# A change to a kernel

A Trainium2 kernel in Tile. Each change is traced through the code before it is run; then its result is given, and at the end why.

## The inputs

From the reference program:

~~~python
D_MODEL = 1024
BATCH = 1
SEQ = 512
DEPTH = 1
HEAD_DIM = 64
N_HEADS_A = 8
N_KV_A = 2
GQA_GROUP = N_HEADS_A // N_KV_A
N_HEADS_B = 8
WIDTH_A = N_HEADS_A * HEAD_DIM
WIDTH_B = N_HEADS_B * HEAD_DIM
KV_WIDTH_A = N_KV_A * HEAD_DIM
IN_WIDTH = WIDTH_A + 2 * KV_WIDTH_A + 3 * WIDTH_B
D_FF = 2816
CONV_WIDTH = 3
GRID_W = 64
ROPE_THETA = 10000.0
ROPE_AXIS_DIM = HEAD_DIM // 2
Q_BLOCK = 128
DIL_BLOCK = 64
DILATED_PATTERNS = ((128, 1), (512, 4), (2048, 16))
NORM_EPS = 1e-6
NEG_INF = -1e30
CTX_LEN = 256
EPS = 1e-6
MIX_WIDTH = D_MODEL
SSD_INNER = MIX_WIDTH // 2
SSD_HEAD_DIM = 64
SSD_HEADS = SSD_INNER // SSD_HEAD_DIM
SSD_GROUPS = 2
SSD_HEADS_PER_GROUP = SSD_HEADS // SSD_GROUPS
SSD_STATE = 128
CONV_WIDTH_2 = 5
CONV_DIM = SSD_INNER + 2 * SSD_GROUPS * SSD_STATE
CHUNK = 128
DT_MIN = 0.001
DT_MAX = 0.1
ATTN_WIDTH = MIX_WIDTH - SSD_INNER
ATTN_Q_HEADS = ATTN_WIDTH // HEAD_DIM
ATTN_KV_HEADS = 2
Q_PER_KV = ATTN_Q_HEADS // ATTN_KV_HEADS
WINDOW = 128
TOP_K = 2
def setup_inputs(seed=0):
    out = dict(first_inputs(seed))
    for name, value in second_inputs(seed + 1).items():
        if name != "x":
            out[name + "_2"] = value
    return out
def setup_inputs(seed=0):
    import zlib
    import numpy as np
    out = dict(_drawn_inputs(seed))
    spreads = {}
    factors = {'conv_b': 4.175,
     'ctx_2': 4.016,
     'b_ada_2': 3.927,
     'norm1_2': 8.0,
     'conv_b_2': 8.0,
     'd_skip_2': 200.0,
     'ssd_norm_2': 8.0,
     'attn_sinks_2': 8.0,
     'norm2_2': 7.364,
     'b_group_2': 8.0,
     'b_expert_2': 8.0,
     'norm_final_2': 23.6}
    for name, (base, spread) in spreads.items():
        noise = np.random.default_rng([zlib.crc32(name.encode()), seed]).standard_normal(out[name].shape)
        drawn = base * np.exp(spread * noise) if base else spread * noise
        out[name] = jnp.asarray(drawn.astype(out[name].dtype))
    for name, factor in factors.items():
        out[name] = (out[name] * factor).astype(out[name].dtype)
    return out
~~~

## The kernel

This version passes the check below. Parts that the changes do not touch are left out, as marked.

~~~python
from contextlib import ExitStack
import numpy as np
import concourse.bass as bass
import concourse.tile as tile
from concourse import mybir
from concourse.bass import ds
# ... lines 7 to 12 stand in the diff
PSUM = bass.MemoryType.PSUM
P = 128
T = 512
D = 1024
NT = T // P
# ... lines 18 to 21 left out
NCTX = 256
# ... lines 23 to 25 left out
NEG = -1e30
def _tables():
# ... lines 28 to 47 left out
    mask2 = np.where(dist <= 128, 0.0, NEG)
    iota256 = np.broadcast_to(np.arange(256)[None], (P, 256))
    slot = np.arange(16)[None] * P + p
    parts = {
        "ident": (p == j), "triF": (p <= j), "triB": (p >= j), "triS": (p < j), "triG": (p > j),
        "ones": np.ones((P, P)), "ca": tok(ca), "sa": tok(sa), "cb": tok(cb), "sb": tok(sb),
        "mask2": mask2, "iota256": iota256, "slot": slot,
# ... lines 55 to 58 left out
    off, at = {}, 0
# ... lines 60 to 65 left out
    bias = []
# ... lines 67 to 78 left out
    off, at = {}, 0
# ... lines 80 to 84 left out
_ROFF, _NR = _offsets(_ROW)
def _layout(i):
# ... lines 87 to 90 left out
    r = {"x": a["x"][0], "ctx": a["ctx_2"][0], "const": _CONST, "bias": _BIAS}
# ... lines 92 to 99 left out
    z, xbc, dt, q, k, v = np.split(w, np.cumsum([512, 1024, 16, 512, 128]), axis=1)
# ... lines 101 to 117 left out
    r["vec"] = np.concatenate([vec[n] for n, _ in _VEC], 1)
    b = a["b_ada_2"][0]
    row = {"qag": a["qa_norm_g"][_PERM], "kag": a["ka_norm_g"][_PERM], "dtb": a["dt_bias_2"].reshape(-1),
           "alog": a["a_log_2"].reshape(-1), "dskip": a["d_skip_2"].reshape(-1), "sink": a["attn_sinks_2"].reshape(-1),
           "rb": np.concatenate([a["b_group_2"][0], a["b_expert_2"][0]]),
# ... lines 123 to 128 stand in the diff
        self.dbg = dbg or {}
        self.n = 0
    def dump(self, name, ap):
        if name in self.dbg:
            self.nc.gpsimd.dma_start(self.dbg[name], ap)
    def name(self, s):
        self.n += 1
# ... lines 136 to 143 stand in the diff
    def v(self, name, i=None, n=1):
        o, w = _VOFF[name]
        return self.vec[:, o:o + w] if i is None else self.vec[:, o + i:o + i + n]
    def open_wp(self, es, wbufs, hbufs, **kw):
        self.wbufs, self.hbufs = wbufs, hbufs
        self.wp = self.pool(es, self.name("wp"), **kw)
    def evac(self, i):
        return False
    def wsplit(self, src, n):
        nc = self.nc
        raw = self.wp.tile([P, 1088], F32, tag="wraw", bufs=self.wbufs, name=self.name("wraw"))
        nc.sync.dma_start(raw[:, :n], src)
        h = self.wp.tile([P, 1088], F32R, tag="wh", bufs=self.hbufs, name=self.name("wh"))
        l = self.wp.tile([P, 1088], F32R, tag="wl", bufs=self.hbufs, name=self.name("wl"))
        nc.scalar.activation(h[:, :n], raw[:, :n], AF.Copy)
        nc.vector.tensor_tensor(l[:, :n], raw[:, :n], h[:, :n], ALU.subtract)
        return h, l
    def wraw(self, src, n):
        raw = self.wp.tile([P, 1088], F32, tag="wraw", bufs=self.wbufs, name=self.name("wraw"))
        self.nc.sync.dma_start(raw[:, :n], src)
        return raw
    def mm3(self, ps, lh, ll, rh, rl, first, last):
        mm = self.nc.tensor.matmul
        mm(ps, lh, rh, start=first, stop=False, skip_group_check=True)
        mm(ps, lh, rl, start=False, stop=False, skip_group_check=True)
        mm(ps, ll, rh, start=False, stop=last, skip_group_check=True)
    def rstd(self, ss, scale, n, pool):
        nc = self.nc
        v = pool.tile([P, 16], F32, tag="rs_v", bufs=3, name=self.name("rsv"))
        nc.vector.tensor_scalar(v[:, :n], ss, scale, EPS, op0=ALU.mult, op1=ALU.add)
# ... lines 174 to 176 left out
    def rownorm(self, xt, pool, junk):
        nc = self.nc
        ss = pool.tile([P, 16], F32, tag="rs_s", bufs=6, name=self.name("rss"))
        nc.scalar.activation(junk, xt, AF.Square, accum_out=ss[:, :1])
        return self.rstd(ss[:, :1], 1.0 / D, 1, pool)
    def rope(self, out, xin, cos, sin, nt, nh, pool):
# ... lines 183 to 186 left out
        for t in range(nt):
# ... lines 188 to 191 left out
            nc.vector.tensor_tensor(a1, xi, cos[:, t, None, :].to_broadcast([P, nh, 64]), ALU.mult)
            nc.gpsimd.tensor_tensor(a2[:, :, :32], xi[:, :, 32:], sin[:, t, None, :32].to_broadcast([P, nh, 32]), ALU.mult)
            nc.gpsimd.tensor_tensor(a2[:, :, 32:], xi[:, :, :32], sin[:, t, None, 32:].to_broadcast([P, nh, 32]), ALU.mult)
            nc.vector.tensor_tensor(out[:, t], a1, a2, ALU.add)
    def headnorm(self, out, psv, nt, nh, pool):
# ... lines 197 to 202 left out
        nc.vector.reduce_sum(out=ss[:, :g], in_=sq[:, :g * 64].rearrange("p (g d) -> p g d", d=64), axis=AX.X)
        r = self.rstd(ss[:, :g], 1.0 / 64, g, pool)
        for t in range(nt):
            nc.vector.tensor_tensor(out[:, t], psv[:, t], r[:, t * nh:(t + 1) * nh, None].to_broadcast([P, nh, 64]), ALU.mult)
    def transT(self, tok, c0, nt=NT, tag="tp"):
        ps = self.ps(tag)
        for t in range(nt):
            self.nc.tensor.transpose(ps[:, t * P:(t + 1) * P], tok[:, t, c0:c0 + P], self.c("ident"))
        return ps
    def stack(self, st, ps, e, n, scale):
        nc = self.nc
        src = ps[64 * e:64 * e + 64, :n]
        if isinstance(scale, float):
            nc.scalar.activation(st[0:64, :n], src, AF.Copy, scale=scale)
            s2 = scale
        else:
            nc.scalar.activation(st[0:64, :n], src, AF.Copy, scale=scale[64 * e:64 * e + 64])
            s2 = scale[0:64]
        nc.vector.scalar_tensor_tensor(st[64:128, :n], src, s2, st[0:64, :n], op0=ALU.mult, op1=ALU.subtract)
    def swap(self, st2, st, n):
        self.nc.gpsimd.tensor_copy(st2[0:64, :n], st[64:128, :n])
        self.nc.gpsimd.tensor_copy(st2[64:128, :n], st[0:64, :n])
# ... lines 225 to 231 stand in the diff
        nconst = _CONST.shape[1]
        self.const = cp.tile([P, nconst], F32, name="const")
        self.vec = cp.tile([P, _NV], F32, name="vec")
        self.row = cp.tile([P, _NR - 3 * D], F32, name="row")
        self.mhalf = cp.tile([P, 16], F32, name="mhalf")
# ... lines 237 to 240 left out
        self.qbg8 = cp.tile([P, 1], F32, name="qbg8")
    def setup2(self, pool):
# ... lines 243 to 246 left out
        nc.scalar.dma_start(self.row, A["row"][:, :_NR - 3 * D].to_broadcast([P, _NR - 3 * D]))
        for i, g in ((0, "qag"), (2, "kag")):
            o, _ = _ROFF[g]
# ... lines 250 to 252 left out
            nc.vector.tensor_tensor(self.tabs[:, i], ca, gr[:, None, :].to_broadcast([P, NT, 64]), ALU.mult)
            nc.vector.tensor_tensor(self.tabs[:, i + 1, :, :32], sa[:, :, :32], gr[:, None, 32:].to_broadcast([P, NT, 32]), ALU.mult)
            nc.vector.tensor_tensor(self.tabs[:, i + 1, :, 32:], sa[:, :, 32:], gr[:, None, :32].to_broadcast([P, NT, 32]), ALU.mult)
        nc.vector.tensor_scalar(self.tabs[:, 0:2], self.tabs[:, 0:2], 0.125, None, op0=ALU.mult)
        nc.vector.tensor_scalar(self.qbg8, self.v("qbg"), 0.125, None, op0=ALU.mult)
    def norm_transpose(self, src, nt, tp, H, L, scale, bias=None, F=None):
        nc = self.nc
        xn = []
        for t in range(nt):
# ... lines 262 to 264 left out
            xn.append(xh)
        w = nt * P
        for k in range(NK):
            ps = self.ps("tp")
            for t in range(nt):
                nc.tensor.transpose(ps[:, t * P:(t + 1) * P], xn[t][:, k * P:(k + 1) * P], self.c("ident"))
            if F is not None:
                nc.scalar.activation(F[:, k, :w], ps[:, :w], AF.Identity, scale=scale(k), bias=bias(k))
            elif bias is None:
                nc.scalar.activation(H[:, k, :w], ps[:, :w], AF.Copy, scale=scale(k))
                nc.vector.scalar_tensor_tensor(L[:, k, :w], ps[:, :w], scale(k), H[:, k, :w], op0=ALU.mult, op1=ALU.subtract)
# ... lines 276 to 295 left out
    def softmax(self, S_ps, pool, bias=None):
        nc = self.nc
        nm = pool.tile([P, 4], F32, tag="nm", bufs=4, name=self.name("nm"))
        pt = pool.tile([P, 512], F32, tag="pt", bufs=3, name=self.name("pt"))
# ... lines 300 to 306 left out
        nc.scalar.activation(pt, src, AF.Exp, bias=nm[:, 0:1], accum_out=nm[:, 2:3])
# ... lines 308 to 311 left out
        ps = self.ps("tp")
        for k in range(4):
            self.nc.tensor.transpose(ps[:, k * P:(k + 1) * P], pt[:, k * P:(k + 1) * P], self.c("ident"))
# ... lines 315 to 318 left out
    def attention(self, pool, getq, getk, getv, mH, mL, gain, bias=None):
# ... lines 320 to 323 left out
        for pr in range(4):
            qs, ks, bt = nxt
            o = self.ps("o")
            for qt in range(NT):
                if qt == 1 and pr < 3:
                    nxt = prep(pr + 1)
                PTs = []
                for e in range(2):
                    S = self.ps("s")
                    nc.tensor.matmul(S, qs[e][:, qt * P:(qt + 1) * P], ks[e][0], start=True, stop=False)
                    nc.tensor.matmul(S, qs[e][:, qt * P:(qt + 1) * P], ks[e][1], start=False, stop=True)
                    pt = self.softmax(S, pool, bt[e][:, 384 - P * qt:896 - P * qt] if bias else None)
                    PT = pool.tile([P, 512], F32, tag="PT", bufs=5, name=self.name("PT"))
# ... lines 337 to 366 left out
    def block1_attention(self, es):
# ... lines 368 to 373 left out
        with ExitStack() as e1:
# ... lines 375 to 389 left out
            st = self.pool(es, "st1")
# ... lines 391 to 422 left out
            kS = []
# ... lines 424 to 435 left out
                        a = st.tile([P, 512], F32R, tag="qs", bufs=4, name=self.name("qs"))
# ... lines 437 to 456 left out
        def bias(h):
            b = st.tile([P, 896], F32, tag="bias", bufs=4, name=self.name("bias"))
# ... lines 459 to 473 left out
    def ffn(self, es):
# ... lines 475 to 482 left out
        tp = self.pool(es, "fft")
        for lo, hi in ((0, 6), (6, 12), (12, 17), (17, 22)):
            gH, gL = [], []
            for i in range(lo, hi):
                uu = []
                for g in range(2):
# ... lines 489 to 497 left out
                    nc.scalar.activation(u, ps, AF.Identity, scale=cw[1], bias=self.v("cb", ch))
# ... lines 499 to 502 left out
                    uu.append(u)
# ... lines 504 to 506 left out
                nc.scalar.activation(h, uu[0], AF.Copy)
                nc.gpsimd.tensor_tensor(l, uu[0], h, op=ALU.subtract)
                gH.append(h)
                gL.append(l)
            nk = hi - lo
            for c in range(2):
                pss = [self.ps(g) for g in ("s", "s", "tp", "tp")]
                for k0 in range(0, nk, 2):
                    m = min(2, nk - k0)
                    wh, wl = [x[:, :m * 512].rearrange("p (k n) -> p k n", k=m) for x in self.wsplit(A["wd"][c][:, lo + k0:lo + k0 + m, :], m * 512)]
                    for t in range(NT):
                        for k in range(m):
                            kk = k0 + k
                            self.mm3(pss[t], gH[kk][:, t * P:(t + 1) * P], gL[kk][:, t * P:(t + 1) * P], wh[:, k, :], wl[:, k, :], kk == 0, kk == nk - 1)
# ... lines 521 to 524 left out
    def open2(self, es, es2):
        cp = self.cp2 = self.pool(es, "cp2", side="right")
        self.modT = cp.tile([P, 48, 2], F32, name="modT")
        self.g1b = cp.tile([P, D], F32, name="g1b")
        self.g2b = cp.tile([P, D], F32, name="g2b")
        self.aff = [cp.tile([P, 8], F32, name=f"aff{i}") for i in range(3)]
# ... lines 531 to 536 stand in the diff
        self.v2 = kv.tile([P, 6, P], F32, name="v2")
    def open_ctx(self, es):
        self.ap = self.pool(es, "adap", side="right")
        self.cA = self.pool(es, "ctxA", side="right")
        self.ces = es
# ... lines 542 to 545 left out
    def ada(self):
        nc, A, tp = self.nc, self.A, self.ap
        for t, n in ((self.g1b, "bg1"), (self.g2b, "bg2")):
            o, w = _ROFF[n]
            nc.scalar.dma_start(t, A["row"][:, o:o + w].to_broadcast([P, w]))
        nc.vector.tensor_scalar(self.cwh[:, :40], self.v("cw2"), 0.5, None, op0=ALU.mult)
# ... lines 552 to 557 stand in the diff
        nc.vector.scalar_tensor_tensor(sc, th, 1.0, self.v("cc"), op0=ALU.add, op1=ALU.mult)
        nc.vector.tensor_scalar(sc, sc, 0.5, None, op0=ALU.mult)
        s3 = sc.rearrange("p (k c) -> p k c", c=2)
        for r in range(3):
# ... lines 562 to 570 left out
            for j in range(4):
                nc.scalar.activation(mr[32 * j:32 * j + 2, :], ps[32 * j:32 * j + 2, :], AF.Copy)
            pt = self.ps("o")
            for b in range(4):
                nc.tensor.transpose(pt[:, b * P:(b + 1) * P], mr[:, b * P:(b + 1) * P], self.c("ident"))
            m = self.modT[:, r * 16:(r + 1) * 16, :]
            nc.vector.tensor_copy(m.rearrange("p (j b) c -> p b j c", j=4), pt.rearrange("p (b j q) -> p b j q", b=4, q=32)[:, :, :, :2])
            nc.vector.tensor_tensor(m, m, self.v("bada")[:, r * 16:(r + 1) * 16, None].to_broadcast([P, 16, 2]), ALU.add)
            if r > 0:
                g, j0 = (self.g1b, 0) if r == 1 else (self.g2b, 2)
                for j in range(2):
                    pb = self.ps("o")
                    q = 32 * (j0 + j)
                    nc.tensor.matmul(pb, self.c("ident")[:, q:q + 1].to_broadcast([P, P]), mr, start=True, stop=True)
                    o = g[:, j * 512:(j + 1) * 512]
                    nc.vector.tensor_tensor(o, pb, o, ALU.add)
            for i, (rr, blk, col, g) in enumerate(((0, 8, 0, "n1"), (0, 8, 1, "n1"), (2, 32, 0, "n2"))):
                if rr == r:
                    nc.vector.scalar_tensor_tensor(self.aff[i], self.modT[:, blk:blk + 8, col], 1.0, self.v(g), op0=ALU.add, op1=ALU.mult)
# ... lines 590 to 592 left out
    def rw(self, name):
        o, w = _ROFF[name]
        return self.row[:, o:o + w]
    def conv5(self, out, ps, ct, n, pool):
# ... lines 597 to 600 left out
        nc.scalar.activation(t[:, :n], ps, AF.Identity, scale=w(2), bias=self.cwh[:, 40 + ct:41 + ct])
# ... lines 602 to 609 left out
        k = [pool.tile([P, 64], F32, tag=f"sp{i}", bufs=1, name=self.name("sp"))[:, :n] for i in range(4)]
        e, s, s2, p = k
        nc.vector.scalar_tensor_tensor(e, z, -1.0, z, op0=ALU.mult, op1=ALU.max)
        nc.scalar.activation(e, e, AF.Exp, scale=-1.0)
# ... lines 614 to 623 left out
    def tok_layout(self, xsT, BT, xs_tok, B_tok, nch, tag="tp"):
# ... lines 625 to 628 left out
                nc.tensor.transpose(ps[:, i * P:(i + 1) * P], xsT[i][:, c * P:(c + 1) * P], self.c("ident"))
# ... lines 630 to 634 left out
                    nc.tensor.transpose(ps[:, (2 * c + g) * P:(2 * c + g + 1) * P], BT[:, g, (c0 + c) * P:(c0 + c + 1) * P], self.c("ident"))
            nc.vector.tensor_copy(B_tok[:, c0:c0 + 2, :].rearrange("p c n -> p (c n)"), ps)
    def decays(self, dt, nch, cp, tp, tag="tp"):
        nc = self.nc
        n = nch * 8
        nc.vector.tensor_tensor(dt, dt, self.rw("dtb")[:, None, :].to_broadcast([P, nch, 16]), ALU.add)
        self.softplus(dt.rearrange("p c h -> p (c h)"), nch * 16, tp)
        mk = lambda s: cp.tile([P, 2, nch, 8], F32, name=self.name(s))
        a, acs, eacs, etot, dec = mk("a"), mk("acs"), mk("eacs"), mk("etot"), mk("dec")
        eA = self.expA.rearrange("p (d h) -> p d h", d=2)
        dt4 = dt.rearrange("p c (d h) -> p d c h", d=2)
        for d in range(2):
            nc.vector.scalar_tensor_tensor(a[:, d], dt4[:, d], -1.0, eA[:, d, None, :].to_broadcast([P, nch, 8]), op0=ALU.mult, op1=ALU.mult)
        ps = self.ps(tag)
        af = a.rearrange("p d c h -> p d (c h)")
        nc.tensor.matmul(ps[:, 0:n], self.c("triF"), af[:, 0], start=True, stop=True)
        nc.tensor.matmul(ps[:, n:2 * n], self.c("triB"), af[:, 1], start=True, stop=True)
        nc.tensor.matmul(ps[:, 2 * n:4 * n], self.c("ones"), a.rearrange("p d c h -> p (d c h)"), start=True, stop=True)
        nc.tensor.matmul(ps[:, 4 * n:5 * n], self.c("triG"), af[:, 0], start=True, stop=True)
        nc.tensor.matmul(ps[:, 5 * n:6 * n], self.c("triS"), af[:, 1], start=True, stop=True)
        fl = lambda x: x.rearrange("p d c h -> p (d c h)")
        nc.vector.tensor_copy(fl(acs), ps[:, :2 * n])
        nc.scalar.activation(fl(eacs), fl(acs), AF.Exp)
        nc.scalar.activation(fl(etot), ps[:, 2 * n:4 * n], AF.Exp)
        nc.scalar.activation(fl(dec), ps[:, 4 * n:6 * n], AF.Exp)
        for d in range(2):
            nc.vector.tensor_tensor(dec[:, d], dec[:, d], dt4[:, d], ALU.mult)
        return a, acs, eacs, etot, dec
    def state(self, xs_tok, B_tok, dec, d, c, tp, tag="s"):
# ... lines 664 to 667 left out
        ps = self.ps(tag)
# ... lines 669 to 676 left out
    def context(self):
        nc, A, tp = self.nc, self.A, self.cA
        xsT = [tp.tile([P, NCTX], F32, name=f"cxs{i}") for i in range(4)]
        BT = tp.tile([P, 2, NCTX], F32, name="cBT")
        dt = tp.tile([P, 2, 16], F32, name="cdt")
        kt = tp.tile([P, 2, P], F32, name="ckt")
        with ExitStack() as e1:
# ... lines 684 to 701 left out
                            nc.tensor.transpose(ps[:, (2 * j + t) * P:(2 * j + t + 1) * P], xc[:, t, (k0 + j) * P:(k0 + j + 1) * P], self.c("ident"))
# ... lines 703 to 705 left out
            with ExitStack() as e2:
                t2 = self.pool(e2, "ctxv", side="right")
                for c in range(3):
                    ps = self.ps("o")
                    for half in range(2):
                        w = self.craw(A["w2"][c][:, 4 * half:4 * half + 4, :], 1024)[:, :1024].rearrange("p (k n) -> p k n", k=4)
                        for i in range(2):
                            for k in range(4):
                                kk = 4 * half + k
                                nc.tensor.matmul(ps[:, i * NCTX:(i + 1) * NCTX], w[:, k, i * P:(i + 1) * P], hcT[:, kk, :],
                                                 start=kk == 0 and i == 0, stop=kk == NK - 1, skip_group_check=True)
                    for i in range(2):
                        ct = 2 * c + i
                        self.conv5(xsT[ct] if ct < 4 else BT[:, ct - 4, :], ps[:, i * NCTX:(i + 1) * NCTX], ct, NCTX, t2)
                ws = [self.craw(A["w2k"][:, 4 * half:4 * half + 4, :], 1088).rearrange("p (k n) -> p k n", k=4) for half in range(2)]
                for t in range(2):
# ... lines 722 to 724 left out
                    nc.scalar.activation(kt[:, t, :], ps[:, :P], AF.Copy)
                    nc.scalar.activation(self.v2[:, 4 + t, :], ps[:, P:2 * P], AF.Copy)
                    nc.vector.tensor_copy(dt[:, t, :], ps[:, 2 * P:272])
        self.kstack2(self.transT(kt, 0, 2, "o"), 512, 256)
        with ExitStack() as e1:
            tp = self.pool(e1, "ctxC", side="right")
            xs_tok = tp.tile([P, 2, 512], F32, name="cxst")
            B_tok = tp.tile([P, 2, 256], F32, name="cBt")
            self.tok_layout(xsT, BT, xs_tok, B_tok, 2, "o")
            a, acs, eacs, etot, dec = self.decays(dt, 2, tp, tp, "o")
            for d, order in ((0, (0, 1)), (1, (1, 0))):
                h = self.h0[d]
                ps = self.state(xs_tok, B_tok, dec, d, order[0], tp, "o")
                nc.scalar.activation(h, ps, AF.Copy)
                ps = self.state(xs_tok, B_tok, dec, d, order[1], tp, "o")
                self.advance(h, h, etot, d, order[1], ps)
        for d in range(2):
            self.dump(f"h0{d}", self.h0[d])
    def kstack2(self, ps, o, n):
        nc = self.nc
        for e in range(2):
            a, b = self.kS[e]
            src = ps[64 * e:64 * e + 64, :n]
            nc.scalar.activation(a[0:64, o:o + n], src, AF.Copy)
            nc.vector.tensor_tensor(a[64:128, o:o + n], src, a[0:64, o:o + n], ALU.subtract)
            nc.gpsimd.tensor_copy(b[0:64, o:o + n], a[64:128, o:o + n])
            nc.gpsimd.tensor_copy(b[64:128, o:o + n], a[0:64, o:o + n])
    def block2_mix(self):
        nc, A = self.nc, self.A
# ... lines 754 to 760 stand in the diff
        qtok = sp.tile([P, NT, 512], F32, name="q2")
        dt = sp.tile([P, NT, 16], F32, name="dt2")
        with ExitStack() as e1:
            hp = self.pool(e1, "hx")
            hH = hp.tile([P, NK, T], F32R, name="hxH")
            hL = hp.tile([P, NK, T], F32R, name="hxL")
            with ExitStack() as e2:
                tp = self.pool(e2, "hxt")
# ... lines 769 to 774 stand in the diff
                    wh, wl = [x[:, :1024].rearrange("p (k n) -> p k n", k=4) for x in self.wsplit(A["w2"][c][:, 4 * half:4 * half + 4, :], 1024)]
                    for i in range(2):
# ... lines 777 to 779 left out
                for i in range(2):
                    ct = 2 * c + i
                    o = xsT[ct] if ct < 4 else BT[:, ct - 4, :] if ct < 6 else CT[:, ct - 6, :]
# ... lines 783 to 786 left out
            def kvdt(t, ps):
                kn = tp.tile([P, P], F32, tag="kn2", bufs=2, name=self.name("kn2"))
                nc.scalar.activation(kn, ps[:, :P], AF.Copy)
                nc.scalar.activation(self.v2[:, t, :], ps[:, P:2 * P], AF.Copy)
                nc.vector.tensor_copy(dt[:, t, :], ps[:, 2 * P:272])
                self.rope(kt[:, t:t + 1, :].rearrange("p t (h d) -> p t h d", d=64), kn.rearrange("p (t h d) -> p t h d", t=1, d=64),
                          cb[:, t:t + 1], sb[:, t:t + 1], 1, 2, tp)
# ... lines 794 to 800 stand in the diff
                    th = tp.tile([P, 512], F32, tag="cvt", bufs=2, name=self.name("zth"))
                    nc.scalar.activation(th, ps, AF.Tanh, scale=0.5)
                    nc.vector.scalar_tensor_tensor(sz[:, 2 * u:2 * u + 2, c * 256:(c + 1) * 256], th.rearrange("p (t n) -> p t n", t=2), 1.0,
                                                   ps.rearrange("p (t n) -> p t n", t=2), op0=ALU.add, op1=ALU.mult)
                return f
            def qf(c):
                def f(u, ps):
                    qn = tp.tile([P, 512], F32, tag="cv", bufs=2, name=self.name("qn2"))
                    nc.scalar.activation(qn, ps, AF.Copy)
# ... lines 810 to 816 left out
        self.wes.close()
        mes = ExitStack()
# ... lines 819 to 830 stand in the diff
            for i in range(4):
                ps = self.ps("tp")
                for c in range(4):
                    nc.tensor.transpose(ps[:, c * P:(c + 1) * P], sz[:, c, i * P:(i + 1) * P], self.c("ident"))
                g = self.gsh[:, i:i + 1]
                nc.scalar.activation(self.mH[:, i, :], ps, AF.Copy, scale=g)
                nc.vector.scalar_tensor_tensor(self.mL[:, i, :], ps, g, self.mH[:, i, :], op0=ALU.mult, op1=ALU.subtract)
# ... lines 838 to 843 stand in the diff
            for c in range(4):
                ws = [[x[:, :1024].rearrange("p (k n) -> p k n", k=4) for x in self.wsplit(A["wo2"][s, c], 1024)] for s in range(2)]
                for u in range(2):
                    ps = self.ps()
                    for j in range(2):
                        t = 2 * u + j
                        for k in range(8):
                            wh, wl = ws[k // 4]
                            self.mm3(ps[:, j * 256:(j + 1) * 256], self.mH[:, k, t * P:(t + 1) * P], self.mL[:, k, t * P:(t + 1) * P], wh[:, k % 4, :], wl[:, k % 4, :], k == 0, k == 7)
                    tmp = tp.tile([P, 512], F32, tag="tmp", bufs=2, name=self.name("tmp"))
                    o = self.xt[:, 2 * u:2 * u + 2, c * 256:(c + 1) * 256]
                    t3 = tmp.rearrange("p (t n) -> p t n", t=2)
                    nc.vector.tensor_tensor(t3, ps.rearrange("p (t n) -> p t n", t=2), self.g1b[:, None, c * 256:(c + 1) * 256].to_broadcast([P, 2, 256]), ALU.mult)
# ... lines 857 to 864 stand in the diff
            for d in range(2):
                c = n if d == 0 else 3 - n
# ... lines 867 to 877 stand in the diff
        q3 = lambda x: x.rearrange("p (h q) -> p h q", q=64)
        cs = slice(c * P, (c + 1) * P)
# ... lines 880 to 922 stand in the diff
        nc.scalar.activation(t3, sz[:, c, :], AF.Square, accum_out=ss[:, :1])
        r = self.rstd(ss[:, :1], 1.0 / 2048, 1, tp)
        nc.vector.tensor_scalar(sz[:, c, :], sz[:, c, :], r[:, :1], None, op0=ALU.mult)
    def q2stack(self, tp, qtok, pr):
        ps = self.transT(qtok, pr * P)
        r = []
        for e in range(2):
            q = tp.tile([P, T], F32R, tag="q2s", bufs=4, name=self.name("q2s"))
            self.stack(q, ps, e, T, 0.125)
            r.append(q)
        return r
# ... lines 934 to 986 stand in the diff
        self.xH = rp.tile([P, NT, D], F32R, name="xH")
        self.xL = rp.tile([P, NT, D], F32R, name="xL")
# ... lines 989 to 993 left out
        with ExitStack() as e1:
            tp = self.pool(e1, "rt", side="right")
# ... lines 996 to 999 left out
            for t in range(NT):
# ... lines 1001 to 1003 left out
                nc.scalar.activation(self.xH[:, t, :], xh, AF.Copy)
                nc.gpsimd.tensor_tensor(self.xL[:, t, :], xh, self.xH[:, t, :], op=ALU.subtract)
                xn.append(xh)
            for k in range(NK):
                ps = self.ps("tp")
                for t in range(NT):
                    nc.tensor.transpose(ps[:, t * P:(t + 1) * P], xn[t][:, k * P:(k + 1) * P], self.c("ident"))
                nc.scalar.activation(h2T[:, k, :], ps, AF.Identity, scale=self.aff[2][:, k:k + 1], bias=self.modT[:, 24 + k, 0:1])
# ... lines 1012 to 1022 left out
            TT(lg, ps[:, :144].rearrange("p (t e) -> p t e", t=NT), self.rw("rb")[:, None, :].to_broadcast([P, NT, 36]), ALU.add)
# ... lines 1024 to 1026 left out
            def first_max(src, n):
                m, eq, ix, oh = new(NT), new(NT, n), new(NT), new(NT, n)
                V.reduce_max(out=m, in_=src, axis=AX.X)
                TT(eq, src, m[:, :, None].to_broadcast([P, NT, n]), ALU.is_equal)
                STT(eq, eq, -64.0, io[:, None, :n].to_broadcast([P, NT, n]), op0=ALU.mult, op1=ALU.add)
                V.tensor_reduce(out=ix, in_=eq, axis=AX.X, op=ALU.min)
# ... lines 1033 to 1041 left out
            pr = new(NT, 4, 8)
# ... lines 1043 to 1047 left out
            m2, i2, _ = first_max(sel, 8)
# ... lines 1049 to 1059 left out
            E = new(2 * NT, 32)
# ... lines 1061 to 1067 left out
                nc.tensor.matmul(o, self.c("triS"), As[:, t], start=True, stop=t == 0)
# ... lines 1069 to 1077 left out
            cn, nb, c2 = new(32), new(32, 4), new(32)
# ... lines 1079 to 1105 left out
            for i, src in enumerate((self.dest, wk)):
                for k in range(2):
                    pt = self.ps("tp")
                    for t in range(NT):
                        nc.tensor.transpose(pt[:, t * P:(t + 1) * P], src[:, k, t:t + 1].to_broadcast([P, P]), self.c("ident"))
# ... lines 1111 to 1146 left out
        nc.scalar.activation(th, pg, AF.Tanh, scale=0.5)
        nc.vector.scalar_tensor_tensor(th, th, 1.0, pg, op0=ALU.add, op1=ALU.mult)
        nc.vector.tensor_tensor(th, pu, th, ALU.mult)
        ps = self.ps("tp")
        for f in range(4):
            nc.tensor.transpose(ps[:, f * P:(f + 1) * P], th[:, f * P:(f + 1) * P], self.c("ident"))
        at = tp.tile([P, 4, P], F32, tag="at", bufs=2, name=self.name("at"))
# ... lines 1154 to 1166 left out
                ps = self.ps("tp")
# ... lines 1168 to 1170 left out
    def open_mw(self, es):
        self.mbufs = 9
        self.mw = self.pool(es, "mwp", reuse_waits="tile")
# ... lines 1174 to 1211 left out
    def overflow(self):
        nc, tc, A = self.nc, self.tc, self.A
        with ExitStack() as e1:
# ... lines 1215 to 1218 left out
            nc.vector.tensor_scalar(slot, self.c("slot")[:, :1], float(NE * CAP), None, op0=ALU.add)
            n = nc.values_load(self.nov[0:1, :], min_val=0, max_val=16)
            with tc.For_i(0, n, 1) as i:
                e = nc.values_load(self.ovexp[0:1, ds(i, 1)], engines=[mybir.EngineType.SP], min_val=0, max_val=NE - 1)
                def wload(W, a, b):
                    w = tp.tile([P, 2048], F32, tag="ow", bufs=4, name=self.name("ow"))
                    nc.sync.dma_start(w, W[ds(e, 1), :, a:b, :].rearrange("a p k n -> p (a k n)"))
# ... lines 1226 to 1231 left out
                for W in (A["mg"], A["mu"]):
                    ps = self.ps()
                    for half in range(2):
                        w = wload(W, 4 * half, 4 * half + 4).rearrange("p (k n) -> p k n", k=4)
# ... lines 1236 to 1238 left out
                    gu.append(ps)
# ... lines 1240 to 1251 left out
    def final(self, es):
        nc, A = self.nc, self.A
        tp = self.pool(es, "fin")
        nf = tp.tile([P, D], F32, name="nfb")
        o, w = _ROFF["nf"]
        nc.scalar.dma_start(nf, A["row"][:, o:o + w].to_broadcast([P, w]))
# ... lines 1258 to 1260 left out
            nc.vector.scalar_tensor_tensor(y, self.xt[:, t, :], r[:, :1], nf, op0=ALU.mult, op1=ALU.mult)
            nc.sync.dma_start(self.out[t * P:(t + 1) * P, :], y)
    def run(self):
# ... lines 1264 to 1272 stand in the diff
                    self.ffn(e2)
# ... lines 1274 to 1279 stand in the diff
                self.route(e)
                self.moe()
                mes.close()
                self.overflow()
            with ExitStack() as e:
                self.final(e)
_INS = ["x", "ctx", "const", "bias", "vec", "row", "w1", "wo1", "wu", "wd", "wada", "w2", "w2k", "wo2", "wr", "mg", "mu", "md"]
# ... lines 1287 to 1297 left out
~~~

## The check

Each version is built for the chip and then run in the instruction-level simulator with its race detector on. The run must end, and the outputs must be finite and agree with the reference within bounds. A version can fail by a data race, a semaphore race, a deadlock, NaN or inf, wrong values, a read of memory that it has not written, or a refusal by the build. The simulator fills memory that was never written with NaN and refuses most reads of bytes that still belong to an earlier tile. Tile gives a tile its slot at its first write; tiles of one tag take their slots in the order in which the code first writes them, while other ready work may be reordered; a deadlock over slots is found when the kernel is built.

## Change 1, to the kernel above

~~~diff
--- before.py
+++ after.py
@@ -7,6 +7,7 @@
 F32 = mybir.dt.float32
 F32R = mybir.dt.float32r
 I32 = mybir.dt.int32
+BF16 = mybir.dt.bfloat16
 AF = mybir.ActivationFunctionType
 ALU = mybir.AluOpType
 AX = mybir.AxisListType
@@ -123,6 +124,8 @@
            "bg1": b[2 * D:3 * D], "bg2": b[5 * D:6 * D], "nf": a["norm_final_2"]}
     r["row"] = np.concatenate([row[n] for n, _ in _ROW])[None]
     return {k: c(v) for k, v in r.items()}
+PS1 = dict(mm=3, s=2, tp=2, o=1)
+PS2 = dict(mm=2, s=3, tp=2, o=1)
 class K:
     def __init__(self, tc, A, out, dbg=None):
         self.tc, self.nc, self.A, self.out = tc, tc.nc, A, out
@@ -136,8 +139,11 @@
         return f"{s}_{self.n}"
     def pool(self, es, name, bufs=1, **kw):
         return es.enter_context(self.tc.tile_pool(name=name, bufs=bufs, **kw))
+    def open_ps(self, es, **bufs):
+        self.psb = bufs
+        self.psp = self.pool(es, self.name("psp"), 1, space=PSUM)
     def ps(self, tag="mm"):
-        return self.psp.tile([P, 512], F32, tag=tag, bufs={"mm": 3, "s": 2, "tp": 2, "o": 1}[tag], name=self.name("ps"))
+        return self.psp.tile([P, 512], F32, tag=tag, bufs=self.psb[tag], name=self.name("ps"))
     def c(self, name):
         o, w = _COFF[name]
         return self.const[:, o:o + w]
@@ -225,7 +231,6 @@
     def setup(self, es):
         self.es = es
         nc, A = self.nc, self.A
-        self.psp = self.pool(es, "psp", 1, space=PSUM)
         cp = self.cp = self.pool(es, "cp")
         self.wes = ExitStack()
         self.open_wp(self.wes, 3, 2)
@@ -531,6 +536,9 @@
         self.cwh = cp.tile([P, 48], F32, name="cwh")
         self.gsh = cp.tile([P, 4], F32, name="gsh")
         self.expA = cp.tile([P, 16], F32, name="expA")
+        self.nsink = cp.tile([P, 8], F32, name="nsink")
+        self.identb = cp.tile([P, P], BF16, name="identb")
+        self.maskb = cp.tile([P, 2, P], BF16, name="maskb")
         kv = self.pool(es2, "kvp", side="right")
         self.h0 = [kv.tile([P, 512], F32, name=f"h0_{d}") for d in range(2)]
         self.kS = [[kv.tile([P, 768], F32R, name=f"k2_{e}_{i}") for i in range(2)] for e in range(2)]
@@ -552,6 +560,10 @@
         nc.vector.tensor_scalar(self.cwh[:, 40:], self.v("cb2"), 0.5, None, op0=ALU.mult)
         nc.vector.tensor_scalar(self.gsh, self.v("gs"), 0.5, None, op0=ALU.mult)
         nc.scalar.activation(self.expA, self.rw("alog"), AF.Exp)
+        nc.vector.tensor_scalar(self.nsink, self.rw("sink"), -1.0, None, op0=ALU.mult)
+        nc.vector.tensor_copy(self.identb, self.c("ident"))
+        for j in range(2):
+            nc.vector.tensor_copy(self.maskb[:, j], self.c("mask2")[:, 256 * j:256 * j + P])
         th = tp.tile([P, 16], F32, name="ath")
         sc = tp.tile([P, 16], F32, name="asc")
         nc.scalar.activation(th, self.v("cc"), AF.Tanh, scale=0.5)
@@ -754,7 +766,6 @@
         es = ExitStack()
         sp = self.pool(es, "ssdp", side="right")
         xs_tok = sp.tile([P, 4, 512], F32, name="xst")
-        B_tok = sp.tile([P, 4, 256], F32, name="Btk")
         BT = sp.tile([P, 2, T], F32, name="BT")
         CT = sp.tile([P, 2, T], F32, name="CT")
         sz = sp.tile([P, NT, 512], F32, name="sz")
@@ -769,6 +780,7 @@
                 self.norm_transpose(self.xt, NT, tp, hH, hL, lambda k: self.aff[0][:, k:k + 1], lambda k: self.modT[:, k, 0:1])
             tp = self.pool(e1, "in2t")
             xsT = [tp.tile([P, T], F32, name=f"xsT{i}") for i in range(4)]
+            B_tok = tp.tile([P, 4, 256], F32, name="Btk")
             for c in range(4):
                 pss = [self.ps() for _ in range(2)]
                 for half in range(2):
@@ -794,7 +806,7 @@
             self.inproj_tok(hH, hL, A["w2k"], kvdt, width=272)
             self.tok_layout(xsT, BT, xs_tok, B_tok, 4)
             hpool = self.pool(es, "ssdh", side="right")
-            st = self.ssd_states(hpool, xs_tok, B_tok, dt)
+            st = self.ssd_states(hpool, tp, xs_tok, B_tok, dt)
             self.kstack2(self.transT(kt, 0), 0, 512)
             def zf(c):
                 def f(u, ps):
@@ -819,12 +831,16 @@
         mx = self.pool(mes, "mx2")
         self.mH = mx.tile([P, 8, T], F32R, name="m2H")
         self.mL = mx.tile([P, 8, T], F32R, name="m2L")
+        self.pes.close()
         with ExitStack() as e1:
+            self.open_ps(e1, **PS2)
             tp = self.pool(e1, "ssdt")
             ap = self.pool(e1, "at2")
             q0 = self.q2stack(ap, qtok, 0)
+            Z = self.ssd_seg(tp, 0, st[1])
             for i in range(4):
-                self.ssd_chunk(tp, i, st, xs_tok, BT, CT, sz, dt)
+                self.ssd_chunk(tp, i, st, Z, xs_tok, BT, CT, sz, dt)
+                Z = self.ssd_seg(tp, i + 1, st[1]) if i < 3 else None
                 q1 = self.q2stack(ap, qtok, i + 1) if i < 3 else None
                 self.attention2(ap, i, q0)
                 q0 = q1
@@ -838,6 +854,8 @@
             self.dump("ssd", sz)
         es.close()
         self.es2.close()
+        self.pes = ExitStack()
+        self.open_ps(self.pes, mm=3, s=2, tp=2, o=1)
         with ExitStack() as e1:
             self.open_wp(e1, 3, 2)
             tp = self.pool(e1, "op2t")
@@ -857,8 +875,8 @@
                     nc.vector.tensor_tensor(o, t3, o, ALU.add)
         mes.close()
         self.dump("x3", self.xt)
-    def ssd_states(self, tp, xs_tok, B_tok, dt):
-        a, acs, eacs, etot, dec = self.decays(dt, 4, tp, tp)
+    def ssd_states(self, cp, tp, xs_tok, B_tok, dt):
+        a, acs, eacs, etot, dec = self.decays(dt, 4, cp, tp)
         H = [[None] * 4, [None] * 4]
         h = [self.h0[0], self.h0[1]]
         for n in range(4):
@@ -867,11 +885,19 @@
                 H[d][c] = h[d]
                 if n < 3:
                     ps = self.state(xs_tok, B_tok, dec, d, c, tp)
-                    h2 = tp.tile([P, 512], F32, name=self.name("h"))
+                    h2 = cp.tile([P, 512], F32, name=self.name("h"))
                     self.advance(h2, h[d], etot, d, c, ps)
                     h[d] = h2
         return H, a, acs, eacs
-    def ssd_chunk(self, tp, c, st, xs_tok, BT, CT, sz, dt):
+    def ssd_seg(self, tp, c, a):
+        nc = self.nc
+        Z = []
+        for d, m in ((0, "triF"), (1, "triB")):
+            z = tp.tile([P, 8, P], F32, tag="Z", bufs=3, name=self.name("Z"))
+            nc.gpsimd.tensor_tensor(z, self.c(m)[:, None, :].to_broadcast([P, 8, P]), a[:, d, c, :, None].to_broadcast([P, 8, P]), op=ALU.mult)
+            Z.append(z.rearrange("p h i -> p (h i)"))
+        return Z
+    def ssd_chunk(self, tp, c, st, Z, xs_tok, BT, CT, sz, dt):
         nc = self.nc
         H, a, acs, eacs = st
         dsk = self.rw("dskip")
@@ -880,43 +906,39 @@
         pc = self.ps()
         for g in range(2):
             nc.tensor.matmul(pc[:, g * P:(g + 1) * P], BT[:, g, cs], CT[:, g, cs], start=True, stop=True)
-        cbm = tp.tile([P, 2, 2, P], F32, tag="cbm", bufs=2, name=self.name("cbm"))
+        cbm = tp.tile([P, 2, 2, P], F32, tag="cbm", bufs=1, name=self.name("cbm"))
         for d, m in ((0, "triF"), (1, "triB")):
             nc.vector.tensor_tensor(cbm[:, d], pc[:, :256].rearrange("p (g i) -> p g i", g=2), self.c(m)[:, None, :].to_broadcast([P, 2, P]), ALU.mult)
-        W = []
+        dx = []
+        for d in range(2):
+            x = tp.tile([P, 512], F32, tag="dx", bufs=2, name=self.name("dx"))
+            nc.gpsimd.tensor_tensor(q3(x), q3(xs_tok[:, c, :]), dt[:, c, 8 * d:8 * d + 8, None].to_broadcast([P, 8, 64]), op=ALU.mult)
+            dx.append(x)
+        t3 = tp.tile([P, 512], F32, tag="yd", bufs=2, name=self.name("yd"))
+        nc.gpsimd.tensor_tensor(q3(t3), q3(xs_tok[:, c, :]), dsk[:, :, None].to_broadcast([P, 8, 64]), op=ALU.mult)
+        W = [[None] * 2, [None] * 2]
         for g in range(2):
-            E = []
-            for d, m in ((0, "triF"), (1, "triB")):
-                pb = self.ps()
-                for r in range(4):
-                    h = 4 * g + r
-                    nc.tensor.matmul(pb[:, r * P:(r + 1) * P], a[:, d, c, h:h + 1].to_broadcast([P, P]), self.c(m), start=True, stop=True)
-                e = tp.tile([P, 512], F32, tag=f"E{d}", bufs=3 - d, name=self.name("E"))
-                for r in range(4):
-                    h = 4 * g + r
-                    nc.vector.tensor_scalar(e[:, r * P:(r + 1) * P], pb[:, r * P:(r + 1) * P], acs[:, d, c, h:h + 1], 0.0, op0=ALU.subtract, op1=ALU.min)
-                nc.scalar.activation(e, e, AF.Exp)
-                for r in range(4):
-                    h = 4 * g + r
-                    nc.vector.scalar_tensor_tensor(e[:, r * P:(r + 1) * P], e[:, r * P:(r + 1) * P], dt[:, c, 8 * d + h:8 * d + h + 1], cbm[:, d, g], op0=ALU.mult, op1=ALU.mult)
-                E.append(e)
-            nc.gpsimd.tensor_tensor(E[0], E[0], E[1], op=ALU.add)
-            W.append(E[0])
+            pb = self.ps()
+            for d, m in ((0, "triG"), (1, "triS")):
+                nc.tensor.matmul(pb, self.c(m), Z[d][:, g * 512:(g + 1) * 512], start=d == 0, stop=d == 1)
+            e = tp.tile([P, 512], F32, tag="E", bufs=2, name=self.name("E"))
+            nc.scalar.activation(e, pb, AF.Exp)
+            for d in range(2):
+                w = tp.tile([P, 512], F32, tag="W", bufs=4, name=self.name("W"))
+                nc.vector.tensor_tensor(w.rearrange("p (r i) -> p r i", r=4), e.rearrange("p (r i) -> p r i", r=4), cbm[:, d, g, None, :].to_broadcast([P, 4, P]), ALU.mult)
+                W[d][g] = w
         po = []
         for d in range(2):
             p2 = self.ps()
             for g in range(2):
                 nc.tensor.matmul(p2[:, g * 256:(g + 1) * 256], CT[:, g, cs], H[d][c][:, g * 256:(g + 1) * 256], start=True, stop=True)
-            t = tp.tile([P, 512], F32, tag=f"yo{d}", bufs=2, name=self.name("yo"))
+            t = tp.tile([P, 512], F32, tag="yo", bufs=2, name=self.name("yo"))
             nc.vector.tensor_tensor(q3(t), q3(p2), eacs[:, d, c, :, None].to_broadcast([P, 8, 64]), ALU.mult)
-            po.append(t)
-        t3 = tp.tile([P, 512], F32, tag="yd", bufs=2, name=self.name("yd"))
-        nc.gpsimd.tensor_tensor(q3(t3), q3(xs_tok[:, c, :]), dsk[:, :, None].to_broadcast([P, 8, 64]), op=ALU.mult)
-        nc.gpsimd.tensor_tensor(po[0], po[0], po[1], op=ALU.add)
-        nc.gpsimd.tensor_tensor(t3, t3, po[0], op=ALU.add)
+            nc.gpsimd.tensor_tensor(t3, t3, t, op=ALU.add)
         py = self.ps()
         for h in range(8):
-            nc.tensor.matmul(py[:, h * 64:(h + 1) * 64], W[h // 4][:, (h % 4) * P:(h % 4 + 1) * P], xs_tok[:, c, h * 64:(h + 1) * 64], start=True, stop=True)
+            for d in range(2):
+                nc.tensor.matmul(py[:, h * 64:(h + 1) * 64], W[d][h // 4][:, (h % 4) * P:(h % 4 + 1) * P], dx[d][:, h * 64:(h + 1) * 64], start=d == 0, stop=d == 1)
         nc.vector.tensor_tensor(t3, py, t3, ALU.add)
         nc.vector.tensor_tensor(sz[:, c, :], t3, sz[:, c, :], ALU.mult)
         ss = tp.tile([P, 16], F32, tag="rs_s", bufs=4, name=self.name("yss"))
@@ -934,53 +956,73 @@
     def attention2(self, tp, pr, qs2):
         nc = self.nc
         o = self.ps("o")
+        kv = (2 * pr) // 4
+        kS = self.kS[kv]
+        nm = tp.tile([P, 6, NT, 2], F32, tag="nm2", bufs=2, name=self.name("nm2"))
+        sk = self.nsink[:, 2 * pr:2 * pr + 2]
         for qt in range(NT):
             lo, hi = max(0, qt - 1), min(NT - 1, qt + 1)
             nk = hi - lo + 1
             n = nk * P
-            PTs = []
+            qs = [q[:, qt * P:(qt + 1) * P] for q in qs2]
+            if n == 256:
+                b = self.ps("s")
+                S1 = [b[:, :256], b[:, 256:]]
+            else:
+                S1 = [self.ps("s")[:, :n] for _ in range(2)]
             for e in range(2):
-                h = 2 * pr + e
-                kS = self.kS[h // 4]
-                qs = qs2[e][:, qt * P:(qt + 1) * P]
-                S1 = self.ps("s")
                 for i in range(2):
-                    nc.tensor.matmul(S1[:, :n], qs, kS[i][:, lo * P:(hi + 1) * P], start=i == 0, stop=i == 1)
-                S2 = self.ps("s")
+                    nc.tensor.matmul(S1[e], qs[e], kS[i][:, lo * P:(hi + 1) * P], start=i == 0, stop=False, skip_group_check=True)
+                ends = ([0] if qt > 0 else []) + ([1] if qt < NT - 1 else [])
+                for j in ends:
+                    nc.tensor.matmul(S1[e][:, (n - P) * j:(n - P) * j + P], self.identb, self.maskb[:, j], start=False, stop=j == ends[-1], skip_group_check=True)
+            S2 = self.ps("s")
+            for e in range(2):
                 for i in range(2):
-                    nc.tensor.matmul(S2[:, :256], qs, kS[i][:, 512:768], start=i == 0, stop=i == 1)
-                pt = tp.tile([P, 640], F32, tag="pt2", bufs=3, name=self.name("pt2"))
-                nm = tp.tile([P, 8], F32, tag="nm2", bufs=4, name=self.name("nm2"))
-                m0 = (lo - qt + 1) * P
-                nc.vector.tensor_tensor_reduce(out=pt[:, :n], in0=S1[:, :n], in1=self.c("mask2")[:, m0:m0 + n], scale=1.0, scalar=-3e38,
-                                               op0=ALU.add, op1=ALU.max, accum_out=nm[:, 0:1])
-                nc.vector.reduce_max(out=nm[:, 1:2], in_=S2[:, :256], axis=AX.X)
-                sk = self.rw("sink")[:, h:h + 1]
-                nc.vector.tensor_scalar(nm[:, 2:3], nm[:, 0:1], nm[:, 1:2], sk, op0=ALU.max, op1=ALU.max)
-                nc.vector.tensor_scalar(nm[:, 2:3], nm[:, 2:3], -1.0, None, op0=ALU.mult)
-                nc.scalar.activation(pt[:, n:n + 256], S2[:, :256], AF.Exp, bias=nm[:, 2:3], accum_out=nm[:, 4:5])
-                nc.scalar.activation(pt[:, :n], pt[:, :n], AF.Exp, bias=nm[:, 2:3], accum_out=nm[:, 3:4])
-                nc.scalar.activation(nm[:, 5:6], sk, AF.Exp, bias=nm[:, 2:3])
-                nc.vector.tensor_scalar(nm[:, 6:7], nm[:, 3:4], nm[:, 4:5], nm[:, 5:6], op0=ALU.add, op1=ALU.add)
-                nc.vector.reciprocal(nm[:, 7:8], nm[:, 6:7])
-                nc.vector.tensor_scalar(pt[:, :n + 256], pt[:, :n + 256], nm[:, 7:8], None, op0=ALU.mult)
-                PT = tp.tile([P, 640], F32, tag="PT2", bufs=5, name=self.name("PT2"))
-                nb = nk + 2
-                for b0, b1 in ((0, 3), (3, nb)) if nb == 5 else ((0, 4),):
-                    p1 = self.ps("tp")
-                    for i in range(b0, b1):
-                        nc.tensor.transpose(p1[:, (i - b0) * P:(i - b0 + 1) * P], pt[:, i * P:(i + 1) * P], self.c("ident"))
+                    nc.tensor.matmul(S2[:, 256 * e:256 * e + 256], qs[e], kS[i][:, 512:768], start=i == 0, stop=i == 1)
+            if n == 256:
+                nc.vector.reduce_max(out=nm[:, 0, qt], in_=b.rearrange("p (e k) -> p e k", e=2), axis=AX.X, negate=True)
+            else:
+                for e in range(2):
+                    nc.vector.reduce_max(out=nm[:, 0, qt, e:e + 1], in_=S1[e], axis=AX.X, negate=True)
+            nc.vector.reduce_max(out=nm[:, 1, qt], in_=S2.rearrange("p (e k) -> p e k", e=2), axis=AX.X, negate=True)
+            nc.vector.tensor_tensor(nm[:, 0, qt], nm[:, 0, qt], sk, ALU.min)
+            nc.vector.tensor_tensor(nm[:, 2, qt], nm[:, 0, qt], nm[:, 1, qt], ALU.min)
+            nb = nk + 2
+            pt = tp.tile([P, 1280], F32, tag="pt2", bufs=2, name=self.name("pt2"))
+            for e in range(2):
+                p1 = pt[:, e * nb * P:(e + 1) * nb * P]
+                nc.scalar.activation(p1[:, :n], S1[e], AF.Exp, bias=nm[:, 2, qt, e:e + 1], accum_out=nm[:, 3, qt, e:e + 1])
+                nc.scalar.activation(p1[:, n:], S2[:, 256 * e:256 * e + 256], AF.Exp, bias=nm[:, 2, qt, e:e + 1], accum_out=nm[:, 4, qt, e:e + 1])
+            PT = tp.tile([P, 1280], F32, tag="PT2", bufs=2, name=self.name("PT2"))
+            for j, b0 in enumerate(range(0, 2 * nb, 4)):
+                b1 = min(b0 + 4, 2 * nb)
+                p1 = self.ps("tp")
+                for i in range(b0, b1):
+                    nc.tensor.transpose(p1[:, (i - b0) * P:(i - b0 + 1) * P], pt[:, i * P:(i + 1) * P], self.c("ident"))
+                if j == 1:
+                    nc.vector.tensor_copy(PT[:, b0 * P:b1 * P], p1[:, :(b1 - b0) * P])
+                else:
                     nc.scalar.activation(PT[:, b0 * P:b1 * P], p1[:, :(b1 - b0) * P], AF.Copy)
-                PTs.append(PT)
-            nb = nk + 2
-            for i in range(nb):
-                blk = lo + i if i < nk else 4 + i - nk
-                for e in range(2):
-                    kv = (2 * pr + e) // 4
-                    nc.tensor.matmul(o[64 * e:64 * e + 64, qt * P:(qt + 1) * P], self.v2[:, blk, 64 * kv:64 * kv + 64], PTs[e][:, i * P:(i + 1) * P],
-                                     start=i == 0, stop=i == nb - 1, skip_group_check=True)
-        nc.scalar.activation(self.mH[:, 4 + pr, :], o, AF.Copy)
-        nc.vector.tensor_tensor(self.mL[:, 4 + pr, :], o, self.mH[:, 4 + pr, :], ALU.subtract)
+            for e in range(2):
+                for i in range(nb):
+                    blk = lo + i if i < nk else 4 + i - nk
+                    j = e * nb + i
+                    nc.tensor.matmul(o[:, qt * P + 64 * e:qt * P + 64 * e + 64], PT[:, j * P:(j + 1) * P], self.v2[:, blk, 64 * kv:64 * kv + 64],
+                                     start=i == 0, stop=i == nb - 1)
+        nc.vector.tensor_tensor(nm[:, 0], nm[:, 2], sk[:, None, :].to_broadcast([P, NT, 2]), ALU.subtract)
+        nc.scalar.activation(nm[:, 5], nm[:, 0], AF.Exp)
+        nc.vector.tensor_tensor(nm[:, 3], nm[:, 3], nm[:, 4], ALU.add)
+        nc.vector.tensor_tensor(nm[:, 3], nm[:, 3], nm[:, 5], ALU.add)
+        nc.vector.reciprocal(nm[:, 3], nm[:, 3])
+        on = tp.tile([P, 512], F32, tag="on2", bufs=1, name=self.name("on2"))
+        g3 = lambda x: x.rearrange("p (g d) -> p g d", d=64)
+        nc.vector.tensor_tensor(g3(on), g3(o), nm[:, 3].rearrange("p t e -> p (t e)")[:, :, None].to_broadcast([P, 8, 64]), ALU.mult)
+        ps = self.ps("tp")
+        for t in range(NT):
+            nc.tensor.transpose(ps[:, t * P:(t + 1) * P], on[:, t * P:(t + 1) * P], self.c("ident"))
+        nc.scalar.activation(self.mH[:, 4 + pr, :], ps, AF.Copy)
+        nc.vector.tensor_tensor(self.mL[:, 4 + pr, :], ps, self.mH[:, 4 + pr, :], ALU.subtract)
     def route(self, es):
         nc, A = self.nc, self.A
         rp = self.rp = self.pool(es, "rp", side="right")
@@ -1264,9 +1306,12 @@
         with ExitStack() as es:
             self.setup(es)
             with ExitStack() as e:
+                self.open_ps(e, **PS1)
                 self.block1_attention(e)
             self.es2 = ExitStack()
             self.open2(es, self.es2)
+            self.pes = ExitStack()
+            self.open_ps(self.pes, mm=3, s=2, tp=2, o=1)
             with ExitStack() as e:
                 self.open_ctx(e)
                 with ExitStack() as e2:
@@ -1274,6 +1319,7 @@
                 self.ada()
                 self.context()
             self.block2_mix()
+            es.enter_context(self.pes)
             with ExitStack() as e:
                 mes = ExitStack()
                 self.open_mw(mes)
~~~

### Trace

1. The diff in order.
   - The name BF16, dicts `PS1` (3+2+2+1) and `PS2` (2+3+2+1), `open_ps`, and `ps` reading `self.psb[tag]`; `setup` no longer opens `psp`.
   - `open2`: new tiles `nsink` [P,8], `identb` [P,P] bf16, `maskb` [P,2,P] bf16, written in `ada`.
   - `block2_mix`: `B_tok` moves from `ssdp` to `in2t`; `ssd_states` takes two pools; PSUM is closed and reopened around the mixing loop; `ssd_seg` runs ahead of each chunk.
   - `ssd_chunk`: decay exponents come from matmuls on `Z`; new tags `E`, `W`, `dx`, `yo`.
   - `attention2`: mask by matmul, late normalisation, output transposed at the end.
   - `run`: PSUM lifetimes.

2. PSUM pools. Each dict sums to 8 one-bank slots, so exactly 16 KiB. Is `psp` ever missing or double? Block 1 opens it in `e`, which closes before `self.pes` opens. `block2_mix` runs `self.pes.close()`, opens PS2 in `e1`, whose `with` also covers the `sz` transposes on "tp", and after `e1` and `es.close()` assigns a fresh `self.pes`. `run` then does `es.enter_context(self.pes)` on that fresh stack, so route, moe and final have a pool. `q2stack` comes after the PS2 open and uses "tp". No PSUM tile is carried over: `st` holds SBUF tiles. The printed lines of `setup` call no `ps`.

3. New constants. `nsink` reads `rw("sink")`, loaded by `self.row`'s DMA in `setup2`. `identb` reads "ident". `maskb[:, j]` reads mask2 columns 0:128 and 256:384; the old code read up to 384 at qt=1 (m0=0, n=384), so both exist. -1e30 fits bf16's exponent. All are written in `ada`, before `block2_mix`, and `cp2` lives in `es`.

4. Moved pools. `B_tok` is read by `tok_layout`'s copy and by `state`, both inside `e1` where `in2t` is open. `decays(dt, 4, cp, tp)` makes a, acs, eacs, etot, dec through `mk` on `cp` = `hpool`, and `h2` also uses `cp`. What leaves in `H, a, acs, eacs` therefore outlives `in2t`; only softplus and state temporaries die with it.

5. Segment sums. Z[k,h,i] = tri[k,i]·a[k,h]. For d=0, lhsT triG has k>m, so pb[m,h,i] = sum over m<k<=i of a, which is acs[i]-acs[m] for i>=m and 0 for i<m. For d=1, triS (k<m) with triB (k>=i) gives the sum over i<=k<m, and 0 for i>=m. Do the two corrupt each other in one bank? At i>m only the first is nonzero, at i<m only the second, at i=m both are 0. exp(pb) is right for both directions and `cbm[:, d]` masks each. a is negative, so no overflow. The diagonal stays in both masks, as in the old E[0]+E[1]. dt has left W and sits in `dx[d]`, indexed by the contracted token m: equal algebra.

6. `py`: for each h, d=0 starts and d=1 stops before the next h starts. The next start clears the bank's bits but not its data, as the Trainium skill's PSUM page says, and finished columns are never added to again. TensorE matmuls complete in program order. The `pb` pair spans the full 512 columns, start on d=0 and stop on d=1.

7. Slots. Z has 3: chunk 0 takes 0 and 1; `ssd_seg(1)` takes 2, then waits for slot 0, freed by chunk 0's pb matmuls, already written earlier in the code. Chunk 3 passes None onward and nobody reads it. W has 4 for 4 tiles per chunk, dx 2 for 2, E 2, yd 2 for one per chunk; `yo` 2. `cbm` with 1 waits for the previous chunk's W products. "mm" at 2: pc, pb, pb, p2, p2, py are each evacuated before the second one after. Every wait points backward.

8. GpSimd operands: Z, dx, t3 and `yo` are all SBUF, so the ban on PSUM for that engine is kept. The VectorE products `on` and `mL` each take one PSUM input.

9. Attention scores. qt=0: lo=0, n=256, ends=[1], mask columns 128:256 with maskb[1]. qt=1: n=384, ends=[0,1], columns 0:128 and 256:384. qt=3: n=256, ends=[0], columns 0:128. The middle block's distance is at most 127, so its mask is zero. With n=256 both heads share bank b: could e=1's start spoil e=0? Its three matmuls, mask included, have all been issued already; only bits are cleared. The mask lands with start=False where that head's matmuls set bits, so it adds. bf16 after F32R still accumulates in fp32 PSUM.

10. "s" at 3: qt=1 holds two S1 and one S2, exactly 3; qt=2 waits for qt=1's exps, which need nothing later. "tp" evacuations follow their transposes; "o" at 1 is freed by the `on` product.

11. Softmax. Negated maxima are combined with min, giving -max(S1,S2,sink). exp is written to pt: nb=5 gives 640 per head, 1280 in all; nb=4 gives 512 per head. Transposes run 0-4, 4-8, 8-10 or 0-4, 4-8, so at most one bank. Does every nm plane get written before it is read whole? Planes 0 to 4 are filled for all qt and both e; plane 0 is then rewritten as nm2-(-sink) = sink-max, and plane 5 gets its exp. The denominator is correct. `negate=True` on `reduce_max` has no printed definition; nothing shown speaks against it.

12. PV. lhsT = PT block [key, query], rhs = v2 [key, 64], output [query, 64] at column qt*128+64e; both are F32. Scale index (t e) matches group index 2t+e. The closing transpose puts 64e+d on partitions and query in columns, the old mH layout. kv=(2*pr)//4 is the same for both heads of a pair.

13. Space in the mixing loop, tabulated parts in bytes. ssdt: Z 12288, cbm 2048, E 4096, W 8192, dx 4096, yo 4096, yd 4096 = 38912, formerly 26624. at2: q2s 8192, pt2 10240, PT2 10240, nm2 384, on2 2048 = 31104. mx2 32768; ssdp 33024 without B_tok; hpool about 13568; kvp 19456; xt 16384; const at least 9792; cp2 about 9.7 KB. That sums near 205 KB of about 212,800 bytes. Widths of vec, the unprinted const parts and small tags are left out, so the total cannot be completed; a few KB remain visible.

14. Forecast: numerics, group starts, slot order and lifetimes all close. The riskiest access is the bf16 mask matmul into the shared bank, closed by start=False after that head's own start. The remaining doubt is SBUF space, whose deciding widths are unprinted, and the builder's view of `negate` and mixed dtypes. A pass is expected.

Verdict before the run: it passes the check (chance of passing: 76 in 100).

### Result

The version passed the check.

## Why change 1 passed

A near version deadlocked:

~~~text
DeadlockException: Deadlock detected!
Tile ps_1351_8038 (needed by I-8039, InstMatmult from kernel.py::977) is waiting for a slot of tag 's' of pool 'psp_612' (bufs=2); all of that tag's slots are held by ps_1349_8028, ps_1350_8029.
Tile wh_1558_9191 (needed by I-9193, InstActivation from kernel.py::163) is waiting for a slot of tag 'wh' of pool 'wp_1546' (bufs=2); all of that tag's slots are held by wh_1548_9075, wh_1551_9081.
Tile wraw_1570_9311 (needed by I-9312, InstDMACopy from kernel.py::160) is waiting for a slot of tag 'wraw' of pool 'wp_1546' (bufs=3); all of that tag's slots are held by wraw_1557_9189, wraw_1560_9195, wraw_1567_9305.
[cut]
~~~

From that version to this one:

~~~diff
--- before.py
+++ after.py
@@ -126,4 +126,5 @@
     return {k: c(v) for k, v in r.items()}
 PS1 = dict(mm=3, s=2, tp=2, o=1)
+PS2 = dict(mm=2, s=3, tp=2, o=1)
 class K:
     def __init__(self, tc, A, out, dbg=None):
@@ -831,5 +832,7 @@
         self.mH = mx.tile([P, 8, T], F32R, name="m2H")
         self.mL = mx.tile([P, 8, T], F32R, name="m2L")
+        self.pes.close()
         with ExitStack() as e1:
+            self.open_ps(e1, **PS2)
             tp = self.pool(e1, "ssdt")
             ap = self.pool(e1, "at2")
@@ -852,4 +855,6 @@
         es.close()
         self.es2.close()
+        self.pes = ExitStack()
+        self.open_ps(self.pes, mm=3, s=2, tp=2, o=1)
         with ExitStack() as e1:
             self.open_wp(e1, 3, 2)
@@ -1306,6 +1311,6 @@
             self.es2 = ExitStack()
             self.open2(es, self.es2)
-            pes = ExitStack()
-            self.open_ps(pes, mm=3, s=2, tp=2, o=1)
+            self.pes = ExitStack()
+            self.open_ps(self.pes, mm=3, s=2, tp=2, o=1)
             with ExitStack() as e:
                 self.open_ctx(e)
@@ -1315,5 +1320,5 @@
                 self.context()
             self.block2_mix()
-            es.enter_context(pes)
+            es.enter_context(self.pes)
             with ExitStack() as e:
                 mes = ExitStack()
~~~

The tightest place is tag `s` in `attention2`. At qt=1 and qt=2, n=384, so `S1 = [self.ps("s")[:, :n] for _ in range(2)]` takes two banks and `S2 = self.ps("s")` a third. Both S1 banks stay held until their exps. Those take `bias=nm[:, 2, qt, e:e + 1]`, the min of `nm[:, 0, qt]` and `nm[:, 1, qt]`, and the latter is the negated maximum of S2. So no S1 bank can be freed before S2 is written: three slots must be live at once. `PS2 = dict(mm=2, s=3, tp=2, o=1)`, opened by `self.open_ps(e1, **PS2)`, gives exactly three, within 8 banks.

The near version kept `s=2` there. Its message says ps_1351_8038 waits for a slot of `s` (bufs=2), both held by ps_1349_8028 and ps_1350_8029: likely S2 and the two S1 tiles of qt=1. The `wh` and `wraw` lines are likely later work stalled behind it. The rule, that a tile waits while all of its tag's slots are held, is in the message; the cycle is in the code.

The kernel before change 1 lived with `s=2` because each head took one S1 and one S2 and finished with both.

On a chip. No chip run of this version is shown, and a pass in the simulator leaves that open.

The trace in hindsight. The forecast was right. Step 10 decided it: qt=1 holds "two S1 and one S2, exactly 3", against `s=3`, and the exps need nothing later; the near version's message confirms that count. One statement is false: step 4 says that `B_tok` is read by `tok_layout`'s copy, but `nc.vector.tensor_copy(B_tok[:, c0:c0 + 2, :].rearrange("p c n -> p (c n)"), ps)` writes it; the access still falls inside `e1`, so the step's conclusion holds. Step 14 ranked the bf16 mask matmul as the riskiest access, while the near run failed on the slots of `s`. Step 13's space total rested on unprinted widths; its listed parts recount to 204752 bytes of about 212,800. The pass settles that doubt for the build, and also the doubts over `negate=True` and the bf16 matmul added to an F32R group.

To carry over. When a softmax is batched over two heads, count the score tiles of one PSUM tag that must be live before the first can be released, at the widest block (here two S1 and one S2), and compare with that tag's bufs.
